# A change to a kernel

A Trainium2 kernel in Tile. Each change is traced through the code before it is run; then its result is given, and at the end why.

## The inputs

From the reference program:

~~~python
D_MODEL = 2048
BATCH = 1
SEQ = 256
DEPTH = 2
N_MEM = 256
GRID_W = 64
HEAD_DIM = 128
MIX_WIDTH = D_MODEL
MEM_HEADS = 4
MEM_WIDTH = MEM_HEADS * HEAD_DIM
TOK_WIDTH = MIX_WIDTH - MEM_WIDTH
CHUNK = 128
A_GROUPS = TOK_WIDTH // HEAD_DIM
A_GROUP_DIM = HEAD_DIM
Q_HEADS = TOK_WIDTH // HEAD_DIM
KV_HEADS = 4
Q_PER_KV = Q_HEADS // KV_HEADS
KV_WIDTH = KV_HEADS * HEAD_DIM
Q_BLOCK = 128
ROPE_THETA = 10000.0
ROPE_PAIRS = HEAD_DIM // 4
D_FF = ((8 * D_MODEL // 3 + 255) // 256) * 256
N_MIXERS = 2
N_A = (DEPTH + 1) // 2
N_B = DEPTH // 2
EPS = 1e-6
kernel_name = "hybrid_gmlp_axial_gqa_memory_encoder"
_drawn_inputs = setup_inputs
def setup_inputs(seed: int = 0) -> dict:
    key = jax.random.key(seed)
    ks = jax.random.split(key, 20)
    f32 = jnp.float32
    def nrm(k, shape, fan_in):
        return jax.random.normal(k, shape, f32) * (fan_in ** -0.5)
    def gain(k, shape):
        return 1.0 + 0.02 * jax.random.normal(k, shape, f32)
    return {
        "x": jax.random.normal(ks[0], (BATCH, SEQ, D_MODEL), f32),
        "mem": jax.random.normal(ks[1], (BATCH, N_MEM, D_MODEL), f32),
        "g_mix": gain(ks[2], (DEPTH, D_MODEL)),
        "g_ffn": gain(ks[3], (DEPTH, D_MODEL)),
        "w_in_a": nrm(ks[4], (N_A, D_MODEL, 2 * TOK_WIDTH + MEM_WIDTH), D_MODEL),
        "g_v_a": gain(ks[5], (N_A, TOK_WIDTH)),
        "w_spatial": nrm(ks[6], (N_A, A_GROUPS, CHUNK, CHUNK), CHUNK),
        "b_spatial": 0.02 * jax.random.normal(ks[7], (N_A, A_GROUPS, CHUNK), f32),
        "w_in_b": nrm(ks[8], (N_B, D_MODEL, TOK_WIDTH + 2 * KV_WIDTH + MEM_WIDTH), D_MODEL),
        "g_q_b": gain(ks[9], (N_B, HEAD_DIM)),
        "g_k_b": gain(ks[10], (N_B, HEAD_DIM)),
        "g_mem": gain(ks[11], (DEPTH, D_MODEL)),
        "w_mem_kv": nrm(ks[12], (DEPTH, D_MODEL, 2 * MEM_WIDTH), D_MODEL),
        "g_mq": gain(ks[13], (DEPTH, HEAD_DIM)),
        "g_mk": gain(ks[14], (DEPTH, HEAD_DIM)),
        "w_out": nrm(ks[15], (DEPTH, MIX_WIDTH, D_MODEL), MIX_WIDTH),
        "w_gate_up": nrm(ks[16], (DEPTH, D_MODEL, 2 * D_FF), D_MODEL),
        "w_down": nrm(ks[17], (DEPTH, D_FF, D_MODEL), D_FF),
    }
def setup_inputs(seed=0):
    import zlib
    import numpy as np
    out = dict(_drawn_inputs(seed))
    spreads = {}
    factors = {'g_mix': 3.162,
     'g_ffn': 3.025,
     'g_v_a': 4.681,
     'b_spatial': 4.845,
     'g_q_b': 8.0,
     'g_k_b': 8.0,
     'g_mem': 8.0,
     'g_mq': 8.0,
     'g_mk': 8.0}
    for name, (base, spread) in spreads.items():
        noise = np.random.default_rng([zlib.crc32(name.encode()), seed]).standard_normal(out[name].shape)
        drawn = base * np.exp(spread * noise) if base else spread * noise
        out[name] = __import__('jax').numpy.asarray(drawn.astype(out[name].dtype))
    for name, factor in factors.items():
        out[name] = (out[name] * factor).astype(out[name].dtype)
    return out
~~~

## The kernel

This version passes the check below.

~~~python
from contextlib import ExitStack
import numpy as np
import concourse.bass as bass
import concourse.tile as tile
from concourse import mybir
from concourse.masks import make_identity
from concourse._compat import with_exitstack
F32 = mybir.dt.float32
F32R = mybir.dt.float32r
U16 = mybir.dt.uint16
AF = mybir.ActivationFunctionType
ALU = mybir.AluOpType
AX = mybir.AxisListType
P = 128
D = 2048
S = 256
DEPTH = 2
HD = 128
TOK = 1536
MEMW = 512
DFF = 5632
GRID_W = 64
ROPE_THETA = 10000.0
EPS = 1e-6
NB = 512
NT = S // P
KD = D // P
KC2 = 2
KC4 = 4
MIX_TILES = 36
FFN_TILES = 26
W_TILES = 3
RAW_TILES = 4
KC3 = 3
COLUMNS = ("mix", "ffn", "mem")
class Parts:
    def __init__(self):
        self.ap, self.whole = {}, {}
    def put(self, kc, t, hi, lo):
        self.ap[kc, t] = (hi, lo)
    def get(self, kc, t):
        return self.ap[kc, t]
@with_exitstack
def encoder(ctx: ExitStack, tc: tile.TileContext, x, x_t, mem, mem_t, columns, w_in_a, g_v_a, spatial_t, w_in_b,
            g_q_b, g_k_b, w_mem_kv, g_mq, g_mk, w_out, w_gate_up, w_down, rope_c, rope_s, out):
    nc = tc.nc
    PS = bass.MemoryType.PSUM
    const = ctx.enter_context(tc.tile_pool(name="const", bufs=1))
    xp = ctx.enter_context(tc.tile_pool(name="xp", bufs=1))
    hp = ctx.enter_context(tc.tile_pool(name="hp", bufs=16))
    wp = ctx.enter_context(tc.tile_pool(name="wp", bufs=W_TILES))
    kp = ctx.enter_context(tc.tile_pool(name="kp", bufs=2))
    sp = ctx.enter_context(tc.tile_pool(name="sp", bufs=4))
    psa = ctx.enter_context(tc.tile_pool(name="psa", bufs=4, space=PS))
    room = {}
    uid = [0]
    def nm(s):
        uid[0] += 1
        return f"{s}_{uid[0]}"
    def big(dt=F32, shape=None):
        return room["p"].tile(shape or [P, NB], dt, tag="a", name=nm("a"))
    def small(n, long=False):
        return sp.tile([P, n], F32, tag=f"{'r' if long else 's'}{n}", name=nm(f"s{n}"), bufs=8 if long else 6)
    def open_rooms(scope, name, tiles, banks):
        room["p"] = scope.enter_context(tc.tile_pool(name=name, bufs=tiles, reuse_waits="tile"))
        room["m"] = scope.enter_context(tc.tile_pool(name=f"ps_{name}", bufs=4 // banks, space=PS))
        room["banks"] = banks
    def banks2():
        return room["m"].tile([P, 2, NB], F32, tag="m", name=nm("m"))
    def misc():
        if room["banks"] == 2:
            return banks2()[:, 0]
        return room["m"].tile([P, NB], F32, tag="m", name=nm("m"))
    def v4(a):
        return a.rearrange("p (c n) -> p c n", n=P)
    def bcast4(col):
        return col.unsqueeze(2).to_broadcast([P, 4, P])
    junk = kp.tile([P, 2 * P], F32, name="junk", bufs=1)
    clock = [0]
    queue = []
    def later(delay, fn):
        queue.append((clock[0] + delay, len(queue), fn))
    def tick():
        clock[0] += 1
        run_due(clock[0])
    def run_due(until):
        while True:
            due = sorted(q for q in queue if q is not None and q[0] <= until)
            if not due:
                return
            queue[due[0][1]] = None
            due[0][2]()
    def flush():
        run_due(1 << 30)
    ident = const.tile([P, P], F32, name="ident")
    make_identity(nc, ident)
    mhalf = const.tile([P, 8], F32, name="mhalf")
    nc.gpsimd.memset(mhalf, -0.5)
    X2 = [[xp.tile([P, 2, NB], F32, name=f"x_{t}_{i}") for i in range(2)] for t in range(NT)]
    X = [[X2[t][j // 2][:, j % 2] for j in range(4)] for t in range(NT)]
    def load_x(t, j):
        nc.sync.dma_start(X[t][j], x[0, t * P:(t + 1) * P, j * NB:(j + 1) * NB])
    cols = const.tile([P, len(COLUMNS) * 32 + 12], F32, name="cols")
    bcol = cols[:, len(COLUMNS) * 32:]
    def gslice(kind, l):
        at = 32 * COLUMNS.index(kind) + 16 * l
        return cols[:, at:at + 16]
    ghead, rope_t = {}, {}
    def held(tile, behind):
        nc.gpsimd.tensor_scalar(tile, behind, 1.0, 0.0, ALU.mult, ALU.add)
    def load_tables(l, behind=None):
        names = [(f"mq{l}", g_mq[l], True), (f"mk{l}", g_mk[l], False)]
        if l:
            names += [("q", g_q_b[0], True), ("k", g_k_b[0], False)]
            r = big()
            for i, (key, src) in enumerate((("c", rope_c), ("s", rope_s))):
                rope_t[key] = v4(r)[:, NT * i:NT * i + NT]
                nc.gpsimd.dma_start(rope_t[key], src.rearrange("(t p) d -> p t d", p=P))
        t = big()
        for i, (key, src, query) in enumerate(names):
            ghead[key] = t[:, i * P:(i + 1) * P]
            if behind is not None:
                held(ghead[key][:, :1], behind)
            nc.gpsimd.dma_start(ghead[key], src.partition_broadcast(P))
            if query:
                nc.gpsimd.tensor_scalar(ghead[key], ghead[key], HD ** -0.5, 0.0, ALU.mult, ALU.add)
    def rsqrt_mean(ss, n, width, r=None):
        m = small(n)
        nc.gpsimd.tensor_scalar(m, ss, 1.0 / width, EPS, ALU.mult, ALU.add)
        if r is None:
            r = small(n, long=True)
        nc.gpsimd.tensor_tensor(r, m, mhalf[:, :n], ALU.pow)
        return r
    def split(src, shape):
        hi = big(F32R, shape)
        lo = big(F32R, shape)
        nc.scalar.copy(hi, src)
        nc.vector.tensor_tensor(lo, src, hi.bitcast(F32), ALU.subtract)
        return hi, lo
    def matmul3(out, a, b, start, stop):
        nc.tensor.matmul(out, lhsT=a[0], rhs=b[0], start=start, stop=False)
        nc.tensor.matmul(out, lhsT=a[1], rhs=b[0], start=False, stop=False)
        nc.tensor.matmul(out, lhsT=a[0], rhs=b[1], start=False, stop=stop)
    def transpose4(src, dst):
        for c in range(4):
            nc.tensor.transpose(dst[:, c * P:(c + 1) * P], src[:, c * P:(c + 1) * P], ident)
    def turned(src, ticks, then, over=False):
        a, b = big(F32, [P, 4, P]), big(F32, [P, 4, P])
        planes, back = [i.bitcast(U16).rearrange("p c n -> p (c n)") for i in (a, b)]
        nc.scalar.copy(planes.rearrange("p (h n) -> p h n", h=2), src.bitcast(U16).rearrange("p (n h) -> p h n", h=2))
        nc.scalar.dma_start_transpose(back.rearrange("p (c n) -> p c n", n=P), planes)
        def finish():
            words = src.rearrange("p (c n) -> p c n", c=4) if over else a
            halves = (src.bitcast(U16) if over else planes).rearrange("p (n h) -> p n h", h=2)
            nc.scalar.copy(halves, back.rearrange("p (h n) -> p n h", h=2))
            then(words)
        later(ticks, finish)
    def square_sum(src, out):
        for i in range(2):
            nc.scalar.activation(junk, src[:, 2 * P * i:2 * P * (i + 1)], AF.Square, accum_out=out[:, i:i + 1])
    def norm_piece(src, t, j, g, parts, keep):
        tp = misc()
        transpose4(src, tp)
        gained(tp, t, j, g, parts, keep)
        return tp
    def kept(dt, shape):
        return hp.tile(shape, dt, tag="h", name=nm("h"))
    def gained(tp, t, j, g, parts, keep):
        hi = keep(F32R, [P, 4, P])
        lo = keep(F32R, [P, 4, P])
        for c in range(4):
            gc = g[:, 4 * j + c:4 * j + c + 1]
            nc.scalar.activation(hi[:, c, :], v4(tp)[:, c, :], AF.Copy, scale=gc)
            nc.vector.scalar_tensor_tensor(lo[:, c, :], v4(tp)[:, c, :], gc, hi[:, c, :].bitcast(F32), ALU.mult,
                                           ALU.subtract)
            parts.put(4 * j + c, t, hi[:, c, :], lo[:, c, :])
        parts.whole[j, t] = hi, lo
    def gained_pair(src, i, g, parts, keep):
        hi = keep(F32R, [P, 2, S])
        lo = keep(F32R, [P, 2, S])
        for c in range(2):
            gc = g[:, 2 * i + c:2 * i + c + 1]
            nc.scalar.activation(hi[:, c], src[:, c], AF.Copy, scale=gc)
            nc.vector.scalar_tensor_tensor(lo[:, c], src[:, c], gc, hi[:, c].bitcast(F32), ALU.mult, ALU.subtract)
            for t in range(NT):
                ts = slice(t * P, (t + 1) * P)
                parts.put(2 * i + c, t, hi[:, c, ts], lo[:, c, ts])
    class Norm:
        def __init__(self):
            self.ss = [small(8, long=True) for _ in range(NT)]
        def add(self, src, t, j):
            square_sum(src, self.ss[t][:, 2 * j:2 * j + 2])
        def finish(self, out=(None, None)):
            self.r = []
            for t in range(NT):
                tot = small(1)
                nc.vector.tensor_reduce(tot, self.ss[t], AX.X, ALU.add)
                self.r.append(rsqrt_mean(tot, 1, D, out[t]))
    def halves(raw, n, step=KC4):
        hi = wp.tile([P, KC4, NB], F32R, tag="whi", name=nm("whi"))[:, :n]
        lo = wp.tile([P, KC4, NB], F32R, tag="wlo", name=nm("wlo"))[:, :n]
        for c in range(0, n, step):
            cut = slice(c, min(c + step, n))
            nc.scalar.copy(hi[:, cut], raw[:, cut])
            nc.vector.tensor_tensor(lo[:, cut], raw[:, cut], hi[:, cut].bitcast(F32), ALU.subtract)
        return [(hi[:, c, :], lo[:, c, :]) for c in range(n)]
    class Linear:
        def __init__(self, parts, w, n0, nk=KD):
            self.parts, self.w, self.n0, self.left, self.first, self.raw = parts, w, n0, nk, True, {}
            self.acc = [psa.tile([P, NB], F32, tag="acc", name=nm("acc")) for _ in range(NT)]
        def fetch(self, k0, n, cuts=None, engine=nc.sync):
            if k0 not in self.raw:
                self.raw[k0] = wp.tile([P, KC4, NB], F32, tag="raw", name=nm("raw"), bufs=RAW_TILES)
            for c, m in cuts or [(0, n)]:
                src = self.w[(k0 + c) * P:(k0 + c + m) * P, self.n0:self.n0 + NB]
                engine.dma_start(self.raw[k0][:, c:c + m], src.rearrange("(c p) n -> p c n", p=P))
        def run(self, units, step=KC2):
            for k0, n in units:
                if k0 not in self.raw:
                    self.fetch(k0, n)
                raw = self.raw.pop(k0)
                parts = halves(raw[:, :n], n, step)
                for s in range(0, n, KC2):
                    m = min(KC2, n - s)
                    self.left -= m
                    for t in range(NT):
                        for c in range(m):
                            matmul3(self.acc[t], self.parts.get(k0 + s + c, t), parts[s + c],
                                    self.first and c == 0, self.left == 0 and c == m - 1)
                    self.first = False
                    tick()
            return self.acc
    kd = [(k, KC4) for k in range(0, KD, KC4)]
    def linear(parts, w, n0, units=kd, nk=KD):
        return Linear(parts, w, n0, nk).run(units)
    def activation_sums(a0, a1, apart=False):
        if apart:
            q = room["p"].tile([P, KC3, NB], F32, tag="T", name=nm("T"), bufs=2)[:, 0].rearrange("p (c n) -> p c n", n=P)
        else:
            q = big(F32, [P, 4, P])
        nc.vector.tensor_tensor(q[:, 0], a1[:, 0], a1[:, 1], ALU.subtract)
        nc.vector.tensor_tensor(q[:, 2], a1[:, 0], a0[:, 0], ALU.subtract)
        nc.vector.tensor_tensor(q[:, 1], a0[:, 0], q[:, 0], ALU.subtract)
        nc.vector.tensor_tensor(q[:, 3], a0[:, 1], q[:, 1], ALU.subtract)
        if apart:
            hi, lo = [kp.tile([P, 4, P], F32R, tag="sg", name=nm("sg"), bufs=2) for _ in range(2)]
            nc.scalar.copy(hi, q)
            nc.vector.tensor_tensor(lo, q, hi.bitcast(F32), ALU.subtract)
        else:
            hi, lo = split(q, [P, 4, P])
        return [(hi[:, i, :], lo[:, i, :]) for i in range(4)]
    class Columns(list):
        def __init__(self, whole):
            self.whole = whole
            super().__init__(whole[:, n] for n in range(2))
    class Pair:
        def __init__(self, parts, sums, w, na, nb, order, fast, into=None, onto=None):
            self.parts, self.sums, self.w, self.na, self.nb = parts, sums, w, na, nb
            self.into, self.onto = into, onto
            self.bank, self.two, self.part, self.ready = {}, {}, {}, {}
            self.order, self.fast = order, fast
            some = [i for i in order if i in fast]
            many = len(order) - len(some)
            self.of = {1: len(some), 5: len(some), 6: len(some), 7: len(some), 8: 2 * many}
            self.most = len(some) + 2 * many
            self.inmost = some[-1] if some else None
            self.out = into
        def run(self, follow=None):
            for n, i in enumerate(self.order):
                self.prepare(i)
                if n + 1 < len(self.order):
                    self.prepare(self.order[n + 1])
                elif follow:
                    follow.prepare(follow.order[0])
                (self.seven if i in self.fast else self.eight)(i, *self.ready.pop(i))
                if i == self.inmost:
                    self.inner()
        def prepare(self, i):
            if i in self.ready:
                return
            raw = self.fetch(i)
            self.ready[i] = (raw,)
            if i in self.fast:
                T = room["p"].tile([P, KC3, NB], F32, tag="T", name=nm("T"), bufs=2)
                w01 = raw[:, 0].unsqueeze(1).to_broadcast([P, 2, NB])
                nc.vector.tensor_tensor(T[:, :2], raw[:, 1:4:2], w01, ALU.add)
                nc.vector.tensor_tensor(raw[:, 0], T[:, 0], raw[:, 3], ALU.add)
                nc.vector.tensor_tensor(T[:, 2], raw[:, 0], raw[:, 2], ALU.add)
                self.ready[i] = raw, T
        def fetch(self, i):
            raw = wp.tile([P, KC4, NB], F32, tag="raw", name=nm("raw"), bufs=RAW_TILES)
            rows = slice(2 * i * P, (2 * i + 2) * P)
            for cut, n0 in ((slice(1, 3), self.na), (slice(0, 4, 3), self.nb)):
                nc.sync.dma_start(raw[:, cut], self.w[rows, n0:n0 + NB].rearrange("(c p) n -> p c n", p=P))
            return raw
        def add(self, name, a, b):
            if name not in self.bank:
                if name in (1, 5, 6, 7):
                    both = (1, 6) if name in (1, 6) else (5, 7)
                    self.two[both] = banks2()
                    self.bank.update({one: self.two[both][:, i] for i, one in enumerate(both)})
                else:
                    self.bank[name] = psa.tile([P, NB], F32, tag="acc", name=nm("acc"))
            self.part.setdefault(name, 0)
            self.part[name] += 1
            matmul3(self.bank[name], a, b, self.part[name] == 1, self.part[name] == self.of.get(name, self.most))
        def seven(self, i, raw, T):
            t2, w00, w10, w11 = halves(raw, KC4)
            t1, t3, t4 = halves(T, KC3)
            get, (q5, s2, q7, q3) = self.parts.get, self.sums[i]
            k0, k1 = 2 * i, 2 * i + 1
            inner = [(1, get(k0, 0), w00), (6, s2, t2), (5, q5, t1), (7, q7, t3)]
            outer = [(2, get(k1, 0), w10), (3, q3, w11), (4, get(k1, 1), t4)]
            if self.bank:
                inner, outer = inner[:2] + outer[:2], inner[2:] + outer[2:]
            for some in (inner, outer):
                for name, a, b in some:
                    self.add(name, a, b)
                tick()
        def eight(self, i, raw):
            done = i == self.order[-1]
            w01, w00, w10, w11 = halves(raw, 4)
            get, k0, k1 = self.parts.get, 2 * i, 2 * i + 1
            for t, names in ((0, (2, 3)), (1, (4, 8))):
                for name, pair in zip(names, ((w00, w10), (w01, w11))):
                    self.add(name, get(k0, t), pair[0])
                    self.add(name, get(k1, t), pair[1])
                if done:
                    self.outer(t)
                tick()
        def inner(self):
            b = self.bank
            E = room["p"].tile([P, 4, NB], F32, tag="e", name=nm("e"), bufs=1)
            nc.scalar.copy(E[:, 0], b[1])
            nc.vector.tensor_tensor(E[:, 3], b[6], E[:, 0], ALU.subtract)
            nc.vector.tensor_tensor(E[:, 1:3], self.two[5, 7], E[:, 3:].to_broadcast([P, 2, NB]), ALU.add)
            nc.vector.tensor_tensor(E[:, 3], b[5], E[:, 2], ALU.add)
            if self.into:
                for t in range(NT):
                    later(1 + t, lambda t=t: self.add_inner(E, t))
            self.whole = E
            self.out = self.into or [[E[:, 2 * t + n] for n in range(2)] for t in range(NT)]
        def add_inner(self, E, t):
            o = self.into[t]
            if t:
                nc.vector.tensor_tensor(o[0], o[0], E[:, 2], ALU.subtract)
                nc.vector.tensor_tensor(o[1], o[1], E[:, 3], ALU.add)
            else:
                nc.vector.tensor_tensor(o.whole, o.whole, E[:, :2], ALU.add)
        def outer(self, t):
            o = self.out
            for n, name in enumerate(((2, 3), (4, 8))[t]):
                op = ALU.subtract if name == 4 and not self.into else ALU.add
                nc.vector.tensor_tensor(o[t][n], self.bank[name], o[t][n], op)
            if self.onto:
                nc.gpsimd.dma_start(self.onto[t], self.whole[:, 2 * t:2 * t + 2], accum_op=ALU.add)
    def head_norm(acc, r, gain, rope=False):
        ss = small(8)
        for t in range(NT):
            for h in range(4):
                hs = slice(h * P, (h + 1) * P)
                nc.scalar.activation(junk[:, :P], acc[t][:, hs], AF.Square, scale=r[t],
                                     accum_out=ss[:, 4 * t + h:4 * t + h + 1])
        rh = rsqrt_mean(ss, 8, HD)
        res = []
        for t in range(NT):
            rr = small(4)
            nc.vector.tensor_scalar(rr, rh[:, 4 * t:4 * t + 4], r[t], None, ALU.mult)
            qn = big()
            for h in range(4):
                hs = slice(h * P, (h + 1) * P)
                nc.vector.scalar_tensor_tensor(qn[:, hs], acc[t][:, hs], rr[:, h:h + 1], gain, ALU.mult, ALU.mult)
            if rope:
                q5 = qn.rearrange("p (n a h e) -> p n a h e", a=2, h=2, e=32)
                t1 = big()
                nc.vector.tensor_tensor(v4(t1), v4(qn), rope_t["c"][:, t, :].unsqueeze(1).to_broadcast([P, 4, P]), ALU.mult)
                t2 = big()
                t25 = t2.rearrange("p (n a h e) -> p n a h e", a=2, h=2, e=32)
                rs4 = rope_t["s"][:, t, :].rearrange("p (a h e) -> p a h e", h=2, e=32)
                for h in range(2):
                    nc.vector.tensor_tensor(t25[:, :, :, h, :], q5[:, :, :, 1 - h, :],
                                            rs4[:, :, h, :].unsqueeze(1).to_broadcast([P, 4, 2, 32]), ALU.mult)
                nc.vector.tensor_tensor(t1, t1, t2, ALU.add)
                qn = t1
            res.append(qn)
        return res
    def heads_T(qn):
        hi = [big(F32R, [P, 2, S]) for _ in range(2)]
        lo = [big(F32R, [P, 2, S]) for _ in range(2)]
        for t in range(NT):
            ts = slice(t * P, (t + 1) * P)
            tp = misc()
            transpose4(qn[t], tp)
            for pr in range(2):
                src = v4(tp)[:, 2 * pr:2 * pr + 2, :]
                nc.scalar.copy(hi[pr][:, :, ts], src)
                nc.vector.tensor_tensor(lo[pr][:, :, ts], src, hi[pr][:, :, ts].bitcast(F32), ALU.subtract)
        return hi, lo
    def attend(qn, waits, keys, values, kv_of, kc0, parts, dma=False):
        st = {}
        def head(p, h):
            return p[0][h // 2][:, h % 2, :], p[1][h // 2][:, h % 2, :]
        def queries():
            st["qT"] = heads_T(qn)
        def scores(pr):
            for h in (2 * pr, 2 * pr + 1):
                kp_ = head(keys(), kv_of(h))
                qp_ = head(st["qT"], h)
                sc = misc()
                for t in range(NT):
                    ts = slice(t * P, (t + 1) * P)
                    matmul3(sc[:, t * S:(t + 1) * S], (qp_[0][:, ts], qp_[1][:, ts]), kp_, True, True)
                nmx = small(2)
                nc.vector.tensor_reduce(nmx, sc.rearrange("p (t k) -> p t k", t=NT), AX.X, ALU.max, negate=True)
                pe = big()
                sm = small(2)
                for t in range(NT):
                    nc.scalar.activation(pe[:, t * S:(t + 1) * S], sc[:, t * S:(t + 1) * S], AF.Exp,
                                         bias=nmx[:, t:t + 1], accum_out=sm[:, t:t + 1])
                rcp = small(2)
                nc.vector.reciprocal(rcp, sm)
                for t in range(NT):
                    nc.vector.tensor_scalar(pe[:, t * S:(t + 1) * S], pe[:, t * S:(t + 1) * S], rcp[:, t:t + 1], None,
                                            ALU.mult)
                st["p", h] = pe
        def turn(pr):
            for h in (2 * pr, 2 * pr + 1):
                pn = st["p", h]
                if dma:
                    def halves_of(whole, h=h):
                        hi, lo = split(whole.rearrange("p (t k) n -> p k t n", t=NT), [P, 2, NT, P])
                        st["t", h] = [a.rearrange("p k t n -> p (k t n)") for a in (hi, lo)]
                    turned(pn, 3, halves_of, True)
                    continue
                pt = misc()
                for t in range(NT):
                    for kc in range(2):
                        nc.tensor.transpose(pt[:, kc * S + t * P:kc * S + (t + 1) * P],
                                            pn[:, t * S + kc * P:t * S + (kc + 1) * P], ident)
                st["t", h] = split(pt, [P, NB])
        def weigh(pr):
            V = values()
            po = misc()
            for hh in range(2):
                h = 2 * pr + hh
                kv = kv_of(h)
                phi, plo = st["t", h]
                for kc in range(2):
                    vhi, vlo = V[kc]
                    vs, ks = slice(kv * P, (kv + 1) * P), slice(kc * S, (kc + 1) * S)
                    matmul3(po[:, hh * S:(hh + 1) * S], (vhi[:, vs], vlo[:, vs]), (phi[:, ks], plo[:, ks]),
                            kc == 0, kc == 1)
            hi, lo = split(po.rearrange("p (h s) -> p h s", h=2), [P, 2, S])
            for hh in range(2):
                for t in range(NT):
                    ts = slice(t * P, (t + 1) * P)
                    parts.put(kc0 + 2 * pr + hh, t, hi[:, hh, ts], lo[:, hh, ts])
        later(waits[0], queries)
        for wait, f in zip(waits[1:], (scores, turn, weigh)):
            for pr in range(2):
                later(wait + pr, lambda f=f, pr=pr: f(pr))
    def scaled(acc, r):
        res = []
        for t in range(NT):
            hi = big(F32R)
            lo = big(F32R)
            nc.scalar.activation(hi, acc[t], AF.Copy, scale=r[t])
            nc.vector.scalar_tensor_tensor(lo, acc[t], r[t], hi.bitcast(F32), ALU.mult, ALU.subtract)
            res.append((hi, lo))
        return res
    mem_r = [const.tile([P, 1], F32, name=f"mem_r{t}") for t in range(NT)]
    class Memory:
        def __init__(self, l):
            self.l, self.parts, self.r = l, Parts(), mem_r
            if l == 0:
                self.norm = Norm()
        def prep(self, delay, apart, behind=None):
            def load(i):
                m = big(shape=[P, 2, S])
                if behind:
                    held(m[:, 0, :1], behind.r[0])
                nc.gpsimd.dma_start(m, mem_t[:, 2 * i:2 * i + 2])
                later(3, lambda: gained_pair(m, i, gslice("mem", self.l), self.parts, big))
                if self.l == 0:
                    j, t = i // 2, i % 2
                    rows = big()
                    held(rows[:, :1], behind.r[0])
                    nc.gpsimd.dma_start(rows, mem[0, t * P:(t + 1) * P, j * NB:(j + 1) * NB])
                    later(3, lambda: squares(rows, j, t))
            def squares(rows, j, t):
                self.norm.add(rows, t, j)
                if (j, t) == (3, NT - 1):
                    self.norm.finish(self.r)
            for i in range(8):
                later(delay + apart * i, lambda i=i: load(i))
        def keys(self):
            acc = linear(self.parts, w_mem_kv[self.l], 0)
            kn = head_norm(acc, self.r, ghead[f"mk{self.l}"])
            def turn():
                self.kT = heads_T(kn)
            later(4, turn)
        def values(self):
            self.V = scaled(linear(self.parts, w_mem_kv[self.l], NB), self.r)
        def attend(self, acc, r, parts, waits, dma):
            attend(head_norm(acc, r, ghead[f"mq{self.l}"]), waits, lambda: self.kT, lambda: self.V, lambda h: h, TOK // P,
                   parts, dma)
    def add_residual(acc, j, norm, g, parts, dma):
        def turn(t):
            if dma:
                turned(X[t][j], 2, lambda a: gained(a.rearrange("p c n -> p (c n)"), t, j, g, parts, kept))
            else:
                norm_piece(X[t][j], t, j, g, parts, kept)
            norm.add(X[t][j], t, j)
            if j == 3 and t == NT - 1:
                norm.finish()
        for t in range(NT):
            if acc:
                nc.vector.tensor_tensor(X[t][j], acc[t], X[t][j], ALU.add)
            later(1 + t, lambda t=t: turn(t))
    def residual_turns(j, norm, g, parts):
        add_residual(None, j, norm, g, parts, j < 2)
    hT = Parts()
    norm = Norm()
    for l in range(DEPTH):
        scope = ExitStack()
        open_rooms(scope, f"mix{l}", MIX_TILES, 1)
        cat = Parts()
        m = Memory(l)
        if l == 0:
            w = w_in_a[0]
            v = [[None] * 3 for _ in range(NT)]
            sb = [[None] * 3 for _ in range(NT)]
            ssv = [small(6, long=True) for _ in range(NT)]
            rv = [None] * NT
            wsT = [None] * 3
            gv = [None] * 3
            def load_spatial(i):
                wsT[i] = big()
                nc.gpsimd.dma_start(v4(wsT[i]), spatial_t[i])
                gv[i] = big()
                nc.gpsimd.dma_start(gv[i], g_v_a[0, i * NB:(i + 1) * NB].partition_broadcast(P))
            def gate_rms(t):
                tot = small(1)
                nc.vector.tensor_reduce(tot, ssv[t], AX.X, ALU.add)
                rv[t] = rsqrt_mean(tot, 1, TOK)
                for c in range(3):
                    nc.vector.scalar_tensor_tensor(v[t][c], v[t][c], rv[t], gv[c], ALU.mult, ALU.mult)
            def gate(t, c):
                sps = misc()
                for g in range(4):
                    gs = slice(g * P, (g + 1) * P)
                    nc.tensor.matmul(sps[:, gs], lhsT=wsT[c][:, gs], rhs=v[t][c][:, gs], start=True, stop=True)
                sb[t][c] = v[t][c]
                nc.vector.tensor_tensor(v4(sb[t][c]), v4(sps), bcast4(bcol[:, 4 * c:4 * c + 4]), ALU.add)
            def turn_u(us, t, c):
                def parts(whole):
                    hi, lo = split(whole, [P, 4, P])
                    for i in range(4):
                        cat.put(4 * c + i, t, hi[:, i, :], lo[:, i, :])
                turned(us, 3, parts, True)
            def load_turned(i):
                turned_x[i] = big(shape=[P, 2, S])
                nc.sync.dma_start(turned_x[i], x_t[:, 2 * i:2 * i + 2])
            def first_piece(i):
                gained_pair(turned_x.pop(i), i, gslice("mix", 0), hT, kept)
            def first_squares(j):
                for t in range(NT):
                    norm.add(X[t][j], t, j)
            def warm_up(n):
                bank = misc()
                for _ in range(n):
                    nc.tensor.matmul(bank[:, :P], lhsT=ident, rhs=ident, start=True, stop=True)
            turned_x = {}
            lin = Linear(hT, w, TOK)
            nc.scalar.dma_start(cols, columns)
            load_turned(0)
            lin.fetch(0, KC4, [(0, 1)], nc.scalar)
            nc.scalar.activation(junk[:, :8], mhalf, AF.Square)
            warm_up(12)
            lin.fetch(0, KC4, [(1, 1)])
            load_turned(1)
            lin.fetch(0, KC4, [(2, 2)])
            for i in (2, 3):
                load_turned(i)
            lin.fetch(4, KC4, [(0, 2), (2, 2)])
            for i in (4, 5):
                load_turned(i)
            first_piece(0)
            first_piece(1)
            lin.run([(0, KC4)], 1)
            lin.fetch(8, KC4, [(0, 2), (2, 2)])
            for i in (6, 7):
                load_turned(i)
            for i in (2, 3):
                first_piece(i)
            lin.run([(4, KC4)])
            lin.fetch(12, KC4, [(0, 2), (2, 2)])
            for i in (4, 5):
                first_piece(i)
            lin.run([(8, KC4)])
            for i in (6, 7):
                first_piece(i)
            lin.run([(12, KC4)])
            acc = lin.acc
            for j in range(4):
                later(j, lambda j=j: [load_x(t, j) for t in range(NT)])
                later(2 + j, lambda j=j: first_squares(j))
            later(6, norm.finish)
            later(7, lambda: load_tables(0, norm.r[0]))
            m.prep(7, 2, norm)
            for i in range(3):
                later(10 + i, lambda i=i: load_spatial(i))
            def gated(c, acc):
                for t in range(NT):
                    v[t][c] = big()
                    nc.scalar.activation(v[t][c], acc[t], AF.Gelu, scale=norm.r[t])
                    square_sum(v[t][c], ssv[t][:, 2 * c:2 * c + 2])
            later(7, lambda: gated(0, acc))
            for c in (1, 2):
                gated(c, linear(hT, w, TOK + c * NB))
            for t in range(NT):
                gate_rms(t)
                for c in range(3):
                    later(3 + 3 * t + c, lambda t=t, c=c: gate(t, c))
            m.attend(linear(hT, w, 2 * TOK), norm.r, cat, (4, 13, 17, 26), True)
            m.keys()
            m.values()
            for c in range(3):
                acc = linear(hT, w, c * NB)
                for t in range(NT):
                    u = big()
                    nc.scalar.activation(u, acc[t], AF.Gelu, scale=norm.r[t])
                    nc.vector.tensor_tensor(u, u, sb[t][c], ALU.mult)
                    later(1 + t, lambda u=u, t=t, c=c: turn_u(u, t, c))
        else:
            w = w_in_b[0]
            own = {}
            load_tables(1)
            m.prep(20, 2)
            acc = linear(hT, w, TOK)
            kn = head_norm(acc, norm.r, ghead["k"], True)
            def turn_k(kn=kn):
                own["k"] = heads_T(kn)
            later(7, turn_k)
            own["v"] = scaled(linear(hT, w, TOK + MEMW), norm.r)
            for c in range(3):
                acc = linear(hT, w, c * NB)
                attend(head_norm(acc, norm.r, ghead["q"], True), (5, 6, 11, 14), lambda: own["k"], lambda: own["v"],
                       lambda h, c=c: (4 * c + h) // 3, 4 * c, cat)
            m.attend(linear(hT, w, TOK + 2 * MEMW), norm.r, cat, (4, 13, 18, 20), False)
            m.keys()
            m.values()
        hF = Parts()
        norm = Norm()
        units = kd if l else [(12, KC4), (0, KC4), (4, KC4), (8, KC4)]
        for j in range(4):
            acc = linear(cat, w_out[l], j * NB, units)
            add_residual(acc, j, norm, gslice("ffn", l), hF, j < 3)
        room.clear()
        scope.close()
        scope = ExitStack()
        open_rooms(scope, f"ffn{l}", FFN_TILES, 2)
        sums = {}
        fast = (0, 1, 2)
        def feature_sums(i):
            j, c = i // 2, 2 * (i % 2)
            whole = []
            for t in range(NT):
                hi, lo = hF.whole[j, t]
                a = big(F32, [P, 2, P])
                nc.vector.tensor_tensor(a, hi[:, c:c + 2].bitcast(F32), lo[:, c:c + 2].bitcast(F32), ALU.add)
                whole.append(a)
            sums[i] = activation_sums(*whole)
        for i in fast:
            later(2 + 2 * i, lambda i=i: feature_sums(i))
        hT = Parts()
        next_norm = Norm()
        for chunk in (range(0, 4), range(4, 8), range(8, 11)):
            aT, aS, half = Parts(), {}, {}
            last = chunk[-1] == 10
            quick = [2 * f + 1 for f in (chunk[:1 + l] if last else (*chunk[:2], chunk[-1]))]
            def turn_a(a, t, f, ticks, aT=aT, aS=aS, half=half, quick=quick, ends=chunk[-1]):
                turned(a, ticks, lambda whole: split_a(whole, t, f, aT, aS, half, quick, ends), True)
            def split_a(whole, t, f, aT, aS, half, quick, ends):
                i = 2 * f + 1
                if i in quick and f < ends:
                    half[i, t] = big(F32, [P, 2, P])
                    nc.scalar.copy(half[i, t], whole[:, 2:4])
                    if t == NT - 1:
                        aS[i] = activation_sums(half[i, 0], half[i, 1])
                hi, lo = split(whole, [P, 4, P])
                if i in quick and f == ends:
                    half[i, t] = whole[:, 2:4]
                    if t == NT - 1:
                        aS[i] = activation_sums(half[i, 0], half[i, 1], True)
                for i in range(4):
                    aT.put(4 * f + i, t, hi[:, i, :], lo[:, i, :])
            pairs = {}
            for f in chunk:
                order, some = ((3, 4, 5, 0, 6, 1, 7, 2), 2) if f == 0 else ((0, 3, 1, 4, 2, 5, 6, 7), 3)
                pairs[f] = Pair(hF, sums, w_gate_up[l], f * NB, DFF + f * NB, order, fast[:some])
            for f, g in pairs.items():
                g.run(pairs.get(f + 1))
                for t in range(NT):
                    a = kp.tile([P, NB], F32, tag="sg", name=nm("sg"), bufs=2)
                    nc.scalar.activation(a, g.out[t][0], AF.Silu, scale=norm.r[t])
                    nc.vector.scalar_tensor_tensor(a, g.out[t][1], norm.r[t], a, ALU.mult, ALU.mult)
                    wait, ticks = (3, 2) if f == chunk[-1] else (11, 3)
                    later(wait + t, lambda a=a, t=t, f=f, ticks=ticks: turn_a(a, t, f, ticks))
            every = [2 * f + c for f in chunk for c in range(2)]
            pairs = []
            for jj in range(2):
                some = quick if l or not last or not jj else []
                order = [i for i in every if i not in some]
                for n, i in enumerate(some):
                    order.insert(1 + n + jj if last else (0, 2, 4 + (not jj))[n], i)
                into = [Columns(X2[t][jj]) for t in range(NT)] if last else None
                onto = None if last else [X2[t][jj] for t in range(NT)]
                pairs.append(Pair(aT, aS, w_down[l], 2 * jj * NB, (2 * jj + 1) * NB, order, some, into, onto))
            for jj, g in enumerate(pairs):
                g.run(None if jj else pairs[1])
                for j in (2 * jj, 2 * jj + 1):
                    if last and l < DEPTH - 1:
                        residual_turns(j, next_norm, gslice("mix", l + 1), hT)
                    elif last:
                        for t in range(NT):
                            parts = 2 if j == 3 and t == NT - 1 else 1
                            for i in range(parts):
                                cs = slice(i * NB // parts, (i + 1) * NB // parts)
                                eng = nc.scalar if i else nc.sync
                                eng.dma_start(out[0, t * P:(t + 1) * P, j * NB + cs.start:j * NB + cs.stop],
                                              X[t][j][:, cs])
        norm = next_norm
        room.clear()
        scope.close()
    flush()
def rope_tables():
    n = HD // 4
    rows, cols = np.divmod(np.arange(S), GRID_W)
    freqs = np.float32(ROPE_THETA) ** (-np.arange(n, dtype=np.float32) / np.float32(n))
    ar = rows.astype(np.float32)[:, None] * freqs
    ac = cols.astype(np.float32)[:, None] * freqs
    c = np.concatenate([np.cos(ar), np.cos(ar), np.cos(ac), np.cos(ac)], axis=-1)
    s = np.concatenate([-np.sin(ar), np.sin(ar), -np.sin(ac), np.sin(ac)], axis=-1)
    return c.astype(np.float32), s.astype(np.float32)
_INS = ["x", "x_t", "mem", "mem_t", "columns", "w_in_a", "g_v_a", "spatial_t", "w_in_b", "g_q_b", "g_k_b", "w_mem_kv",
        "g_mq", "g_mk", "w_out", "w_gate_up", "w_down"]
def laid_out(inputs):
    given = {name: np.asarray(a) for name, a in inputs.items()}
    def turned(a):
        return a[0].T.reshape(KD, P, S).transpose(1, 0, 2)
    given["x_t"], given["mem_t"] = turned(given["x"]), turned(given["mem"])
    vectors = [given[f"g_{kind}"].reshape(2 * KD, P).T for kind in COLUMNS]
    given["columns"] = np.concatenate(vectors + [given["b_spatial"][0].T], axis=1)
    given["spatial_t"] = given["w_spatial"][0].reshape(3, 4, P, P).transpose(0, 3, 1, 2)
    return {name: np.ascontiguousarray(given[name]) for name in _INS}
def kernel(**inputs):
    import concourse.bacc as bacc
    from concourse.bass_utils import run_bass_kernel_spmd
    nc = bacc.Bacc("TRN2", target_bir_lowering=False, num_devices=1)
    given = laid_out(inputs)
    given["rope_c"], given["rope_s"] = rope_tables()
    arrays, args = {}, []
    for name, a in given.items():
        arrays[f"in_{name}"] = a
        args.append(nc.dram_tensor(f"in_{name}", a.shape, mybir.dt.from_np(a.dtype), kind="ExternalInput").ap())
    args.append(nc.dram_tensor("out_0", (1, S, D), F32, kind="ExternalOutput").ap())
    with tile.TileContext(nc, schedule_with_timeline_sim=True) as tc:
        encoder(tc, *args)
    res = run_bass_kernel_spmd(nc, [arrays], core_ids=[0])
    return res.results[0]["out_0"]
~~~

## The check

Each version is built for the chip and then run in the instruction-level simulator with its race detector on. The run must end, and the outputs must be finite and agree with the reference within bounds. A version can fail by a data race, a semaphore race, a deadlock, NaN or inf, wrong values, a read of memory that it has not written, or a refusal by the build. The simulator fills memory that was never written with NaN and refuses most reads of bytes that still belong to an earlier tile. Tile gives a tile its slot at its first write; tiles of one tag take their slots in the order in which the code first writes them, while other ready work may be reordered; a deadlock over slots is found when the kernel is built.

## Change 1, to the kernel above

~~~diff
--- before.py
+++ after.py
@@ -144,15 +144,15 @@
     def transpose4(src, dst):
         for c in range(4):
             nc.tensor.transpose(dst[:, c * P:(c + 1) * P], src[:, c * P:(c + 1) * P], ident)
-    def turned(src, ticks, then, over=False):
+    def turned(src, ticks, then, over=False, copy=nc.scalar.copy):
         a, b = big(F32, [P, 4, P]), big(F32, [P, 4, P])
         planes, back = [i.bitcast(U16).rearrange("p c n -> p (c n)") for i in (a, b)]
-        nc.scalar.copy(planes.rearrange("p (h n) -> p h n", h=2), src.bitcast(U16).rearrange("p (n h) -> p h n", h=2))
+        copy(planes.rearrange("p (h n) -> p h n", h=2), src.bitcast(U16).rearrange("p (n h) -> p h n", h=2))
         nc.scalar.dma_start_transpose(back.rearrange("p (c n) -> p c n", n=P), planes)
         def finish():
             words = src.rearrange("p (c n) -> p c n", c=4) if over else a
             halves = (src.bitcast(U16) if over else planes).rearrange("p (n h) -> p n h", h=2)
-            nc.scalar.copy(halves, back.rearrange("p (h n) -> p n h", h=2))
+            copy(halves, back.rearrange("p (h n) -> p n h", h=2))
             then(words)
         later(ticks, finish)
     def square_sum(src, out):
@@ -384,24 +384,29 @@
                 qn = t1
             res.append(qn)
         return res
-    def heads_T(qn):
+    def heads_T(qn, dma=False):
         hi = [big(F32R, [P, 2, S]) for _ in range(2)]
         lo = [big(F32R, [P, 2, S]) for _ in range(2)]
-        for t in range(NT):
+        def halves_of(t, whole):
             ts = slice(t * P, (t + 1) * P)
-            tp = misc()
-            transpose4(qn[t], tp)
             for pr in range(2):
-                src = v4(tp)[:, 2 * pr:2 * pr + 2, :]
+                src = whole[:, 2 * pr:2 * pr + 2, :]
                 nc.scalar.copy(hi[pr][:, :, ts], src)
                 nc.vector.tensor_tensor(lo[pr][:, :, ts], src, hi[pr][:, :, ts].bitcast(F32), ALU.subtract)
+        for t in range(NT):
+            if dma:
+                turned(qn[t], 3, lambda whole, t=t: halves_of(t, whole), True, nc.vector.tensor_copy)
+            else:
+                tp = misc()
+                transpose4(qn[t], tp)
+                halves_of(t, v4(tp))
         return hi, lo
-    def attend(qn, waits, keys, values, kv_of, kc0, parts, dma=False):
+    def attend(qn, waits, keys, values, kv_of, kc0, parts, dma=None, dma_heads=False):
         st = {}
         def head(p, h):
             return p[0][h // 2][:, h % 2, :], p[1][h // 2][:, h % 2, :]
         def queries():
-            st["qT"] = heads_T(qn)
+            st["qT"] = heads_T(qn, dma_heads)
         def scores(pr):
             for h in (2 * pr, 2 * pr + 1):
                 kp_ = head(keys(), kv_of(h))
@@ -430,7 +435,7 @@
                     def halves_of(whole, h=h):
                         hi, lo = split(whole.rearrange("p (t k) n -> p k t n", t=NT), [P, 2, NT, P])
                         st["t", h] = [a.rearrange("p k t n -> p (k t n)") for a in (hi, lo)]
-                    turned(pn, 3, halves_of, True)
+                    turned(pn, 3, halves_of, True, dma)
                     continue
                 pt = misc()
                 for t in range(NT):
@@ -622,7 +627,7 @@
                 gate_rms(t)
                 for c in range(3):
                     later(3 + 3 * t + c, lambda t=t, c=c: gate(t, c))
-            m.attend(linear(hT, w, 2 * TOK), norm.r, cat, (4, 13, 17, 26), True)
+            m.attend(linear(hT, w, 2 * TOK), norm.r, cat, (4, 13, 17, 26), nc.scalar.copy)
             m.keys()
             m.values()
             for c in range(3):
@@ -636,18 +641,19 @@
             w = w_in_b[0]
             own = {}
             load_tables(1)
-            m.prep(20, 2)
+            m.prep(28, 2)
             acc = linear(hT, w, TOK)
             kn = head_norm(acc, norm.r, ghead["k"], True)
             def turn_k(kn=kn):
-                own["k"] = heads_T(kn)
+                own["k"] = heads_T(kn, True)
             later(7, turn_k)
             own["v"] = scaled(linear(hT, w, TOK + MEMW), norm.r)
             for c in range(3):
                 acc = linear(hT, w, c * NB)
-                attend(head_norm(acc, norm.r, ghead["q"], True), (5, 6, 11, 14), lambda: own["k"], lambda: own["v"],
-                       lambda h, c=c: (4 * c + h) // 3, 4 * c, cat)
-            m.attend(linear(hT, w, TOK + 2 * MEMW), norm.r, cat, (4, 13, 18, 20), False)
+                attend(head_norm(acc, norm.r, ghead["q"], True), ((4, 8, 13, 18), (4, 8, 13, 16), (5, 6, 11, 14))[c],
+                       lambda: own["k"], lambda: own["v"], lambda h, c=c: (4 * c + h) // 3, 4 * c, cat,
+                       None if c else nc.vector.tensor_copy, c < 2)
+            m.attend(linear(hT, w, TOK + 2 * MEMW), norm.r, cat, (4, 13, 18, 20), None)
             m.keys()
             m.values()
         hF = Parts()
~~~

### Trace

**Step 1. Hunks.**
- `turned`: new parameter `copy`, used for both u16 plane copies. Touches two tag "a" tiles and one transposing DMA.
- `heads_T`: new `dma` path through `turned(..., 3, ..., True, nc.vector.tensor_copy)`, with hi/lo written 3 ticks later.
- `attend`: `dma` is now a copy function or `None`; `dma_heads` is new.
- Layer 0: passes `nc.scalar.copy`.
- Layer 1: `m.prep(20, 2)` becomes `m.prep(28, 2)`; `own["k"]` goes by DMA; waits are `(4,8,13,18)`, `(4,8,13,16)`, `(5,6,11,14)`; chunk 0 has DMA queries and turns, chunk 1 has DMA queries only. Pool "a" keeps 36 slots and the "m" PSUM tag keeps 4.

**Step 2. Is the VectorE copy legal and exact?** It moves u16 to u16, SBUF to SBUF. The Trainium skill says VectorE computes in fp32 and integers are exact below 2^24, so 16-bit values survive. The destination overlaps neither `a` nor `b`. The transposes stay on `nc.scalar`, so there is one transposing stream. `words = src.rearrange("p (c n) -> p c n", c=4)` gives four transposed blocks, the layout `v4(tp)` had. Nothing fails here.

**Step 3. Are hi/lo written before they are read?** One `linear` makes 8 ticks. With T0 = 0, K ends at 8, V at 16, chunk 0 at 24, chunk 1 at 32, chunk 2 at 40, and the memory query at 48.
- Keys: `turn_k` at 15, finish at 18; the first scores come at 32.
- Chunk 0: queries 28, finish 31, scores 32 and 33; turns 37 and 38, finishes 40 and 41, weigh 42 and 43.
- Chunk 1: queries 36, finish 39, scores 40 and 41, turns 45 and 46, weigh 48 and 49.
- Chunk 2: queries 45, scores 46 and 47, weigh 54.

Every reader follows its writer. `lambda whole, t=t` binds t.

**Step 4. Memory loads.** `load(i)` runs at 28+2i, up to 42, and `gained_pair` at 31..45. `m.keys()` starts reading at 48, so its parts exist. They are 16 tiles of tag "a", all held until `m.values()`.

**Step 5. Do 36 slots suffice?** Tiles live after clock 38 are: tables 2, keys 4, V 4, chunk 0's `pe` 4 and `back` 4, chunk 1's q 2 and `back` 2, memory parts 8, loads 2. The sum is 32. At 39 `gained_pair(4)` runs first, because `load(4)` was queued at T0, and leaves 33. The query finish frees one `back` and writes four tiles: 36. That just fits.

**Step 6. Clock 40 to 43.** `load(6)` gives 34. Chunk 1's scores for heads 0 and 1 use kv `(4+h)//3` = 1, 1, the last reads of key pair 0, so two key tiles and query pair 0 go free. That leaves 32 after both `pe`. The two turn finishes keep 32. `head_norm` of chunk 2 peaks at 32+4 = 36, then the rope tile is freed: 33. After 41 there are 34. After 43, with both weighs of chunk 0 done, the list is: gain table 1, V 4, key pair 1 2, `cat` of chunk 0 4, chunk 1 `pe` 4, memory parts 14, load 1, chunk 2 q 2, which is 32.

**Step 7. Clock 45 and 46, in queue order.** At 45: turn(0) of chunk 1 (queued at 32), queries of chunk 2 (queued at 40), `gained_pair(7)` (queued at 42). At 46: turn(1) of chunk 1, then scores(0) of chunk 2. At 47: scores(1) of chunk 2. Only at 48 comes weigh(0) of chunk 1.
Turn(0) leaves 34. The queries' transposes free both q tiles, 32, and four query tiles make 36. `gained_pair(7)` then wants two more.

**Step 8. Is a count above 36 already a deadlock?** Not by itself: other ready work may move ahead if it needs no new "a" tile. Turn(1)'s transposes into `pt` free two `pe` tiles, giving 34; `gained_pair(7)` takes 36 and ends at 35. Step 7's excess therefore resolves.

**Step 9. The same test on the code before the change.** There the order was turns of chunk 1 at 43 and 44, queries at 45, weigh(0) at 46 ahead of scores(0). Fixed tiles are 1+4+2+4+16 = 27. Turned tiles 8 plus queries 4 make 39, but weigh(0)'s `po` follows `tp`, `tp` in the "m" tag, so it gets a bank, and its matmuls free four turned tiles: 35. The model agrees with that version passing.

**Step 10. Turn(1) splits in the new order.** Fixed tiles are again 27. With turned heads 0 and 1 (4) and queries (4) the total is 35. Banks: `pt` of heads 2 and 3, then `sc` of chunk 2's heads 0 and 1. Those scores free query pair 0: 33. Split of head 2: 35. Split of head 3: `hi` takes 36, `lo` needs a 37th.
Occupied: 27 + turned 6 + `hi` 1 + query pair 1 2 = 36.

**Step 11. Can anything later free a slot?**
- Query pair 1 and key pair 1 need the score matmuls of both heads 2 and 3. The banks hold `pt` of head 3 (its `lo` read is pending), `sc` 0, `sc` 1 and `sc` 2: all four. `sc` 3 has none.
- `sc` 0 is freed by the `AF.Exp` into `pe`, a tag "a" tile whose first write comes after the blocked `lo`.
- Turned tiles need weigh(0)'s `po`, which stands behind `sc` 3 in the "m" tag.
- V waits for chunk 2's weigh.
- Memory parts need the values linear. Its `acc` banks need the memory query's `head_norm`, which writes `qn`, also behind `lo`. The gain table waits for that `head_norm` too.
- `cat` tiles wait for `w_out`.

Each release depends on `lo`, or on a bank that does. The cycle closes.

**Step 12. The rest.** `held` in `load_tables(1)` is skipped since `behind` is None. Layer 0 keeps its copies and order. No semaphore is hand-written.

**Step 13. Weighing.** Values, legality and read-after-write order hold up. Moving chunk 1's weigh from 46 to 48, behind both of chunk 2's scores, puts eight turned tiles beside the queries and 16 memory parts with four banks and 36 slots. The forecast is a slot deadlock found at build time. The remaining doubt is that the count exceeds the pool by a single slot.

Verdict before the run: it deadlocks (chance of passing: 24 in 100).

### Result

The version deadlocked.

~~~text
DeadlockException: Deadlock detected!
Tile acc_1600_9463 (needed by I-9473, InstMatmult from kernel.py::141) is waiting for a slot of tag 'acc' of pool 'psa' (bufs=4); all of that tag's slots are held by acc_1463_8799, acc_1464_8800, acc_1552_9197, acc_1553_9198.
Tile a_1518_9050 (needed by I-9052, InstTensorTensor from kernel.py::138) is waiting for a slot of tag 'a' of pool 'mix1' (bufs=36); all of that tag's slots are held by a_1243_7660, a_1302_8035, a_1304_8037, a_1309_8058, a_1310_8059, a_1311_8062, a_1312_8063, a_1362_8379, a_1363_8380, a_1401_8538, a_1402_8539, a_1407_8578, a_1408_8579, a_1425_8638, a_1426_8639, a_1435_8686, a_1436_8687, a_1478_8855, a_1479_8856, a_1486_8898, a_1487_8899, a_1492_8935, a_1493_8936, a_1494_8939, a_1495_8940, a_1500_8982, a_1501_8983, a_1503_8991, a_1504_8992, a_1506_8996, a_1508_8998, a_1511_9017, a_1512_9018, a_ [cut]
Tile m_1537_9124 (needed by I-9125, InstMatmult from kernel.py::141) is waiting for a slot of tag 'm' of pool 'ps_mix1' (bufs=4); all of that tag's slots are held by m_1516_9044, m_1519_9053, m_1524_9070, m_1532_9107.
Tile whi_1638_9653 (needed by I-9655, InstTensorCopy from kernel.py::204) is waiting for a slot of tag 'whi' of pool 'wp' (bufs=3); all of that tag's slots are held by whi_1603_9467, whi_1606_9499, whi_1615_9553.
Tile raw_1675_9861 (needed by I-9862, InstDMACopy from kernel.py::216) is waiting for a slot of tag 'raw' of pool 'wp' (bufs=4); all of that tag's slots are held by raw_1637_9651, raw_1648_9695, raw_1657_9745, raw_1669_9812.
If the tiles on a line above must be live at the same time, raise bufs= for their tag or give some of them another tag.
  line 774, in kernel: with tile.TileContext(nc, schedule_with_timeline_sim=True) as tc:
~~~

## Trying a fix

Steps 10 and 11 found it. `a_1518` is the `lo` of turned head 3, the 37th of `bufs=36`; `m_1537` is the fourth score bank, behind four held "m" tiles. The "a" list is cut. Chunk 1's `(4, 8, 13, 16)` puts weigh behind chunk 2's scores. A repair must weigh heads 0 and 1 before them; `(4, 8, 11, 14)` does.

~~~diff
--- before.py
+++ after.py
@@ -651,5 +651,5 @@
             for c in range(3):
                 acc = linear(hT, w, c * NB)
-                attend(head_norm(acc, norm.r, ghead["q"], True), ((4, 8, 13, 18), (4, 8, 13, 16), (5, 6, 11, 14))[c],
+                attend(head_norm(acc, norm.r, ghead["q"], True), ((4, 8, 13, 18), (4, 8, 11, 14), (5, 6, 11, 14))[c],
                        lambda: own["k"], lambda: own["v"], lambda h, c=c: (4 * c + h) // 3, 4 * c, cat,
                        None if c else nc.vector.tensor_copy, c < 2)
~~~

Chunk 1 turns at 43 and 44, reaching 36 tiles. Chunk 2's queries at 45 transpose both q tiles into two banks; weigh(0) at 46 takes a third and frees four turned tiles. Its second split tile waits until scores(0) frees query pair 0, with weigh(1) still holding the fourth bank. This is the passing kernel's order there. The risk is the one-slot margin, since `gained_pair(7)` now comes at 45, and any fault the deadlock hid. Chance of passing: 82 in 100.

The patched version passed the check.

The run confirms that the build ends and the outputs agree; the patched version was not run on a chip. The patch cures the fault and keeps every DMA path, giving up only chunk 1's two-tick delay of turns and weighs. "must weigh heads 0 and 1 before them" is too strong: before `scores(1)` would do by step 11. In "weigh(1) still holding the fourth bank" the word "still" is wrong: its `po` comes after both `sc` of `scores(0)` in the tag, so it can take the fourth bank only once they have theirs. The slot margin stays unproven.

## Why change 1 failed

The deciding rule is stated under "The check": tiles of one tag are first written in code order, so a full tag holds back each later tile of it, even one whose consumer would free slots. Before the change, `(5, 6, 11, 14)` for each chunk of queries protected these lines. Chunk 1's weighs were queued eight ticks ahead of chunk 2's, and the first one, at 46, came before chunk 2's first scores in the queue.

On a chip. The build stops while the instructions are being ordered, so no program exists and nothing reaches a chip.

The trace in hindsight. The forecast was right, and by the real cause: steps 10 and 11 decided it. One sentence of step 2 is false: "The destination overlaps neither `a` nor `b`". The first copy writes `planes`, which is `a` itself. The copies are safe because each reads one tile and writes another, so the verdict does not change. The deadlock bears out the one-slot excess that step 13 left in doubt, and step 8, which let the earlier excess at clock 45 resolve. The patched version passed with the DMA paths and `m.prep(28, 2)` kept, so neither is the fault by itself. Step 9's account of why the earlier kernel passed rests on a model of the ordering that no message shows in detail.

To carry over. When a change delays a consumer such as `weigh` in a tick queue, list which later-queued blocks now come before it. Then count both the SBUF slots and the PSUM banks at that point, because the consumer that frees slots may stand behind a full bank tag.
